# A change to a kernel

A Trainium2 kernel in raw Bass. Each change is traced through the code before it is run; then its result is given, and at the end why.

## The inputs

From the reference program:

~~~python
D_MODEL = 1024
BATCH = 1
SEQ = 1024
DEPTH = 2
DEC_BATCH = 8
DEC_SEQ = 1
PAST_LEN = 256
PAGE_SIZE = 128
N_A_LAYERS = DEPTH // 2
N_B_LAYERS = DEPTH - N_A_LAYERS
GROUP_SIZE = 16
N_GROUPS = D_MODEL // GROUP_SIZE
STATE_DIM = 64
N_HEADS = 8
HEAD_DIM = D_MODEL // N_HEADS // 2
ROT_DIM = HEAD_DIM // 4
ROPE_THETA = 500000.0
D_FF = ((8 * D_MODEL // 3 + 255) // 256) * 256
Q_BLOCK = 128
EPS = 1e-5
NEG = -1e30
kernel_name = "yoco_s5_diffattn_step"
~~~

The reference program's inputs, by name, type and shape:

~~~text
x_prompt: float32 [1, 1024, 1024]
x_sample: float32 [8, 1, 1024]
cache_k: float32 [20, 128, 8, 2, 64]
cache_v: float32 [20, 128, 8, 128]
state_ssm_re: float32 [1, 8, 64, 64]
state_ssm_im: float32 [1, 8, 64, 64]
page_table: int32 [8, 2]
mix_norm: float32 [2, 1024]
ffn_norm: float32 [2, 1024]
kv_norm: float32 [1024]
final_norm: float32 [1024]
ssm_a_re: float32 [1, 64, 64]
ssm_a_im: float32 [1, 64, 64]
ssm_log_dt: float32 [1, 64]
ssm_b_re: float32 [1, 64, 64, 16]
ssm_b_im: float32 [1, 64, 64, 16]
ssm_c_re: float32 [1, 64, 16, 64]
ssm_c_im: float32 [1, 64, 16, 64]
ssm_d: float32 [1, 1024]
glu_w_a: float32 [1, 1024, 1024]
glu_w_b: float32 [1, 1024, 1024]
w_q: float32 [1, 1024, 1024]
w_k: float32 [1024, 1024]
w_v: float32 [1024, 1024]
lambda_q1: float32 [1, 64]
lambda_k1: float32 [1, 64]
lambda_q2: float32 [1, 64]
lambda_k2: float32 [1, 64]
subln: float32 [1, 128]
w_o: float32 [1, 1024, 1024]
ffn_w_gate: float32 [2, 1024, 2816]
ffn_w_up: float32 [2, 1024, 2816]
ffn_w_down: float32 [2, 2816, 1024]
~~~

## The kernel

This version passes the check below. Parts that the changes do not touch are left out, as marked.

~~~python
import math
from contextlib import ExitStack
import numpy as np
import concourse.bass as bass
from concourse import mybir
F32 = mybir.dt.float32
F32R = mybir.dt.float32r
BF16 = mybir.dt.bfloat16
I32 = mybir.dt.int32
ALU = mybir.AluOpType
ACT = mybir.ActivationFunctionType
AXX = mybir.AxisListType.X
AXY = mybir.AxisListType.XY
ds = bass.ds
P = 128
DM = 1024
KT = DM // P
SEQ = 1024
NS = 8
T = SEQ + NS
NC = 3
CW = T // NC
TB = CW // 4
DFF = 2816
FT = DFF // P
NIT = FT // 2
NH = 8
HC = 16
HD = 64
ROT = 16
EPS = 1e-5
PAGE = 128
NPG = 2
NG = 64
ST = 64
L = 8
NB = SEQ // L
PAIRS = NG // 2
PARTS = 4
PP = PAIRS // PARTS
GP = NG // PARTS
KQ = KT // PARTS
NW = 9
NJ, NI = 16, 8
NN = NW + NJ + NI
BW = NS + NB
HW_ = NS + 1 + NB
UW = 2 * NS + NB
XCH = 8
LAM_INIT = 0.8 - 0.6 * math.exp(-0.3)
TWO_PI = 2.0 * math.pi
MAGIC = 12582912.0
# ... lines 53 to 56 left out
SIN_SCALE = 6.283185
PI_SCALE = 3.1415925
HALF_PI = 1.57079625
N_UNITS = 2 * KT + 2 * (3 * FT) + 3 * KT + KT
SEG1 = 108
U_GLU, U_FFN0 = 0, 2 * KT
U_KVQ = U_FFN0 + 3 * FT
U_O = U_KVQ + 3 * KT
U_FFN1 = U_O + KT
GL0, DN0, OP0 = 3, 8, 6
def build(nc, d):
    ctx = ExitStack()
    with ctx:
        top = [((nc.sbuf_base + 31) // 32) * 32]
        def place(name, shape, dt, at=None):
            size = int(np.prod(shape[1:])) * (2 if dt == BF16 else 4)
            size = (size + 31) // 32 * 32
            if at is None:
                at = top[0]
                top[0] += size
                return nc.alloc_sbuf_tensor_at(name, shape, dt, offset=at)
            off = at[0]
            at[0] += size
            assert at[0] <= at[1], (name, at)
            return nc.alloc_sbuf_tensor_at(name, shape, dt, offset=off)
        def sem(name):
            return ctx.enter_context(nc.semaphore(name))
        X_AT = top[0]
        X = place("X", [P, KT, T], F32)
        RAW_AT = top[0]
# ... lines 87 to 89 left out
        ident = place("ident", [P, P], F32)
# ... lines 91 to 111 left out
        kS = place("kS", [P, KT, NS], F32)
        vS = place("vS", [P, NH, NS], F32)
        dsc = place("dsc", [P, 16], F32)
        tmpd = place("tmpd", [P, 72], F32)
        ACT_AT = top[0]
        act_hi = place("act_hi", [P, KT, T], F32R)
        act_lo = place("act_lo", [P, KT, T], F32R)
        HID_AT = top[0]
        hid_hi = place("hid_hi", [P, 2, 2, T], F32R)
        hid_lo = place("hid_lo", [P, 2, 2, T], F32R)
        MISC_AT = top[0]
        END = nc.sbuf_usable_end
# ... lines 124 to 127 left out
        R = place("R", [P, T], F32, misc)
        gate = place("gate", [P, NC, CW], F32, misc)
        Z = nc.alloc_sbuf_tensor_at("Z", [P, KT, T], F32, offset=HID_AT)
        Y = nc.alloc_sbuf_tensor_at("Y", [P, KT, T], F32, offset=ACT_AT)
# ... lines 132 to 158 left out
        H = [place(f"H{i}", [P, 2, PP, HW_], F32, ra) for i in range(2)]
# ... lines 160 to 162 left out
        RT = place("RT", [P, PP, 2, P], F32, rb)
# ... lines 164 to 166 left out
        TM = place("TM", [P, PP, 2, P], F32, rb)
# ... lines 168 to 188 left out
        cosr = place("cosr", [P, T], F32, re_)
        sinr = place("sinr", [P, T], F32, re_)
        rf = [ACT_AT, HID_AT]
        kh = place("kh", [P, 2, 2, SEQ // 2], F32, rf)
        qd = place("qd", [P, 2, 2, SEQ], F32, rf)
        vT = nc.alloc_sbuf_tensor_at("vT", [P, 2, SEQ], F32, offset=RAW_AT)
        vtok = place("vtok", [P, 2, KT, P], F32, rf)
        prob = place("prob", [P, 2, 2, SEQ], F32, rf)
        wmix = place("wmix", [P, 2, SEQ], F32, rf)
        wT = place("wT", [P, 2, SEQ], F32, rf)
        O = nc.alloc_sbuf_tensor_at("O", [P, NH, KT, P], F32, offset=HID_AT)
        rq = [RAW_AT + 2 * 16384, RAW_AT + 2 * 16384 + 8192]
        osq = place("osq", [P, KT, P], F32, rq)
        sums = place("sums", [P, 2, NH * KT], F32, rq)
        esq = place("esq", [P, NH * KT], F32, rq)
        rg = [MISC_AT, END]
        kpg = place("kpg", [P, 2, DM], F32, rg)
        qb = place("qb", [P, 2, DM], F32, rg)
        stok = place("stok", [P, NPG, NS * HC], F32, rg)
        newl = place("newl", [P, NS, HC], F32, rg)
        p2 = place("p2", [P, 2 * P + 1], F32, rg)
        wtok = place("wtok", [P, 3, 64], F32, rg)
        wnew = place("wnew", [P, P], F32, rg)
        oS = nc.alloc_sbuf_tensor_at("oS", [P, NS, NH], F32, offset=HID_AT + NH * KT * P * 4)
        assert HID_AT + (NH * KT * P + NS * NH) * 4 <= MISC_AT
        oS2 = place("oS2", [P, NS, NH], F32, rg)
        qrow = place("qrow", [NS, HC, 8, 8], F32, rg)
        orow = qrow[:].rearrange("b c m j -> b (c m j)")
        wpad = nc.alloc_sbuf_tensor_at("wpad", [P, NPG, NS, NH, NS], F32, offset=RAW_AT + 8192)
        vpg = nc.alloc_sbuf_tensor_at("vpg", [P, 4, DM], F32, offset=MISC_AT)
        pair = [ctx.enter_context(nc.psum_tensor(f"pair{i}", [P, 1024], F32)) for i in range(4)]
        bank = [pair[i // 2][:, (i % 2) * 512:(i % 2) * 512 + 512] for i in range(8)]
        const0_in, const_in, b_loaded = sem("const0_in"), sem("const_in"), sem("b_loaded")
        x_in = [sem(f"x_in{n}") for n in range(NC)]
        w_in = [sem(f"w_in{r}") for r in range(4)]
        w_split, w_used = sem("w_split"), sem("w_used")
        w_hi_done = sem("w_hi_done")
        dve_chain, pool_chain, act_chain = sem("dve_chain"), sem("pool_chain"), sem("act_chain")
        nm_sq, nm_add, nm_ss, nm_std, nm_diag = sem("nm_sq"), sem("nm_add"), sem("nm_ss"), sem("nm_std"), sem("nm_diag")
        nm_bc, nm_r = sem("nm_bc"), sem("nm_r")
        at_tmp, at_hi, at_lo = sem("at_tmp"), sem("at_hi"), sem("at_lo")
        u_done = sem("u_done")
        xb_in = [sem(f"xb_in{j}") for j in range(XCH)]
        nb_sq, nb_ss, nb_std = sem("nb_sq"), sem("nb_ss"), sem("nb_std")
        s5_act = sem("s5_act")
        s5_pad = sem("s5_pad")
        s5_small = sem("s5_small")
        s5_zero = sem("s5_zero")
        s5_w, s5_g = sem("s5_w"), sem("s5_g")
        s5_sum, s5_sin, s5_sq, s5_cb, s5_sb = (sem(x) for x in ("s5_sum", "s5_sin", "s5_sq", "s5_cb", "s5_sb"))
        s5_bb, s5_bp = sem("s5_bb"), sem("s5_bp")
        s5_t, s5_rt, s5_k, s5_kc = (sem(x) for x in ("s5_t", "s5_rt", "s5_k", "s5_kc"))
        s5_v, s5_vs, s5_vsc, s5_h, s5_fin = (sem(x) for x in ("s5_v", "s5_vs", "s5_vsc", "s5_h", "s5_fin"))
        s5_y, s5_gelu = sem("s5_y"), sem("s5_gelu")
        s5_ti = sem("s5_ti")
# ... lines 244 to 265 left out
        op_ready, op_added = sem("op_ready"), sem("op_added")
        d_wp, d_row, d_ot = sem("d_wp"), sem("d_row"), sem("d_ot")
        on_r, on_p = sem("on_r"), sem("on_p")
        d_sc, d_hi, d_lo = sem("d_sc"), sem("d_hi"), sem("d_lo")
# ... lines 270 to 273 left out
        slots = [(tt % 4, tt in (0, 1, 2 * KT, 2 * KT + 1)) for tt in range(3 * KT)]
        n_out = [16 * sum(1 for s, r in slots if s == x and not r) for x in range(4)]
        def bc(ap, axis, shape):
            return ap.unsqueeze(axis).to_broadcast(shape)
        def by_bank(ap, w):
            return ap.rearrange("p (g b s) -> p g b s", g=2, s=64)[:, :, 0:w // 64]
        def by_key(ap):
            return ap.rearrange("p (b g s) -> p g b s", g=2, s=64)
        def cs(n):
            return slice(n * CW, (n + 1) * CW)
        def settle(eng):
            eng.sem_inc(passed, 1)
        class Chain:
            def __init__(self, eng, own, base=0, settle=False):
                self.eng, self.own, self.base, self.n, self.settle = eng, own, base, 0, settle
            def add(self, ins):
                self.n += 1
                ins.then_inc(self.own, 1)
            def sync(self):
                self.eng.wait_ge(self.own, self.base + self.n)
                if self.settle:
                    settle(self.eng)
            def step(self, ins):
                self.add(ins)
                self.sync()
        def attention_steps(eng, step):
            for v in range(NH * KT):
                step(v, v // KT, KT - 1 - v % KT)
        @block.sync
        def _(sp):
            def const(dst, src, late=1):
                n_const[late] += 16
                sp.dma_start(dst, src).then_inc(const_in if late else const0_in, 16)
# ... lines 307 to 310 left out
            for j in range(XCH):
# ... lines 312 to 314 left out
                if j == 0:
                    const(blk1[:], d["c_blk"])
                    const(ident[:], d["c_ident"])
                    const(negid[:], d["c_negid"])
                    const(d32[:], d["s_d"])
# ... lines 320 to 370 left out
            def load_units(first, last):
                with sp.Fori(0, (last - first) // 4) as b:
                    for r in range(4):
                        sp.wait_ge(w_split, b * 4 + (first + r - 3))
                        sp.dma_start(w_raw[:, r, :],
                                     d["w"][ds(b * 4 + (first + r), 1)].rearrange("o p n -> (o p) n")
                                     ).then_inc(w_in[r], 16)
# ... lines 378 to 385 left out
            def load_head(h, par):
                for g in range(2):
                    rows = slice(64 * g, 64 * g + 64)
                    for c in range(2):
                        sp.dma_start(kh[rows, par, 1 - c, :].rearrange("p (b s) -> p b s", s=64),
                                     k_v[ds(h * 2 + c, 1), :, 0:SEQ].rearrange("o p (b g s) -> (o p) b g s", g=2, s=64)[:, :, g]
                                     ).then_inc(hd_in[par], 16)
                        sp.dma_start(qd[rows, par, 1 - c, :],
                                     q_v[ds(h * 2 + c, 1), :, 0:SEQ].rearrange("o p t -> (o p) t")
                                     ).then_inc(hd_in[par], 16)
                sp.dma_start(vT[:, par, :], d["vt"][ds(h, 1), :, 0:SEQ].rearrange("o e t -> (o e) t")
                             ).then_inc(hd_in[par], 16)
            def load_keys(b, par):
                sp.wait_ge(d_red, b * 2 + 1)
                sp.dma_start(qb[:, par, :], d["qrow"][ds(b, 1), :].to_broadcast([P, DM])
                             ).then_inc(kpg_in[0], 16)
                for j in range(NPG):
                    page = sp.value_load(ptab[0:1, ds(b * 2 + j, 1)], min_val=0, max_val=d["n_pages"] - 1)
                    sp.dma_start(kpg[:, j, :], d["cache_k"][ds(page, 1)].rearrange("o p n -> (o p) n")
                                 ).then_inc(kpg_in[j], 16)
            for par in range(2):
                load_head(par, par)
            sp.wait_ge(d_qrow, 1)
            sp.dma_start(d["qrow"], qrow[:].rearrange("b c m j -> b (c m j)")).then_inc(d_qout, 16)
            sp.wait_ge(d_qout, 16)
            with sp.Fori(0, NH // 2 - 1) as hh:
# ... lines 412 to 418 left out
            def load_values(b, par):
                for j in range(NPG):
                    page = sp.value_load(ptab[0:1, ds(b * 2 + j, 1)], min_val=0, max_val=d["n_pages"] - 1)
                    sp.dma_start(vpg[:, 2 * par + j, :], d["cache_v"][ds(page, 1)].rearrange("o p n -> (o p) n")
                                 ).then_inc(vpg_in[2 * par + j], 16)
            def load_unit(u):
                sp.dma_start(w_raw[:, u % 4, :], d["w"][u]).then_inc(w_in[u % 4], 16)
            for par in range(2):
                load_values(par, par)
            sp.wait_ge(a_vt, NH)
            load_unit(SEG1)
            load_unit(SEG1 + 1)
# ... lines 431 to 446 left out
            def split(u, r, q, first):
                pool.wait_ge(w_in[r], q * 16 + 16)
                if not first:
                    pool.wait_ge(w_used, u - 2)
                    settle(pool)
                g.tensor_copy(w_hi[:, r, :], w_raw[:, r, :]).then_inc(w_hi_done, 1)
                pool.wait_ge(w_hi_done, u + 1)
                settle(pool)
                g.tensor_tensor(w_lo[:, r, :], w_raw[:, r, :], w_hi[:, r, :].bitcast(F32), ALU.subtract
                                ).then_inc(w_split, 1)
            def split_units(first, last):
                with pool.Fori(first // 4, last // 4) as b:
                    for r in range(4):
                        split(b * 4 + r, r, b, False)
# ... lines 461 to 486 left out
        def _(act):
            a = nc.scalar
            def square(v, i, k, n):
                if v or i >= 3:
                    act.wait_ge(nm_add, i + (24 * v - 2))
                a.activation(sq[:, n if v == 1 else i % 3, :], X[:, k, cs(n)], ACT.Square).then_inc(nm_sq, 1)
            def root(v, n):
                act.wait_ge(nm_ss, 3 * v + n + 1)
                a.activation(std[0:TB, n, :], bank[7][0:TB, 4 * n:4 * n + 4], ACT.Sqrt,
                             scale=1.0 / DM, bias=eps_t[0:TB, :]).then_inc(nm_std, 1)
            def row(v, n):
                act.wait_ge(nm_bc, 3 * v + n + 1)
                a.activation(R[:, cs(n)], bank[6][:, 0:CW], ACT.Copy).then_inc(nm_r, 1)
            def high(w, first, last):
                for i in range(first, last):
                    n, k = i // KT, i % KT
                    act.wait_ge(at_tmp, 24 * w + i + 1)
                    a.activation(act_hi[:, k, cs(n)], tmp[:, i % 4, :], ACT.Copy).then_inc(at_hi, 1)
            def norm_after(v, w, chunk):
                chunk(0)
# ... lines 507 to 535 left out
            def tables(q):
                CB, SB = CBs[q % 2], SBs[q % 2]
# ... lines 538 to 549 left out
            def padded(q):
                act.wait_ge(s5_bb, q + 1)
                if q == 0:
                    act.wait_ge(s5_pad, 1)
                if q >= 2:
                    act.wait_ge(s5_k, 2 * (q - 1))
                for g2 in range(2):
                    rows = slice(64 * g2, 64 * g2 + 64)
                    last = a.activation(bpad[rows, q % 2, :, :, g2, :], bbar[rows, q % 2, 0:2], ACT.Copy)
                last.then_inc(s5_bp, 1)
            def turned(q):
                if q:
                    act.wait_ge(s5_vs, q)
                for r in range(4):
                    act.wait_ge(s5_t, 4 * q + r + 1)
                    a.activation(RT[:, 2 * r:2 * r + 2, :, :].rearrange("p a c n -> p (a c n)"),
                                 bank[4 + r], ACT.Copy).then_inc(s5_rt, 1)
            def samples(q):
                act.wait_ge(s5_vs, q + 1)
                if q >= 2:
                    act.wait_ge(s5_h, 2 * (q - 1))
                a.activation(vsb[:, q % 2].rearrange("p a x b -> p (a x b)"), bank[7][:, 0:2 * PP * NS], ACT.Copy
                             ).then_inc(s5_vsc, 1)
            def kernel_out(q):
                if q:
                    act.wait_ge(t_in, 256 * q)
                for r in range(2):
                    act.wait_ge(s5_k, 2 * q + r + 1)
                    a.activation(Kc[:, 4 * r:4 * r + 4, :].rearrange("p a n -> p (a n)"), bank[4 + r][0:32, :], ACT.Copy
                                 ).then_inc(s5_kc, 1)
            def gelu(q):
                if q:
                    act.wait_ge(z_out, 144 * q)
                for r in range(8):
                    act.wait_ge(s5_y, 8 * q + r + 1)
                    a.activation(zblk[:].rearrange("p (a y) n -> p a y n", y=2)[:, 2 * (r // 2):2 * (r // 2) + 2, r % 2, :],
                                 bank[4 + r % 4][:, 0:2 * BW].rearrange("p (a n) -> p a n", a=2),
                                 ACT.Gelu_apprx_tanh).then_inc(s5_gelu, 1)
# ... lines 588 to 604 left out
            for k in range(KT):
                act.wait_ge(z_in[max(k // 2 - 1, 0)], 16)
                a.activation(act_hi[:, k, 0:SEQ].rearrange("p (b s) -> p b s", s=L),
                             Z[:, k, 0:SEQ].rearrange("p (s b) -> p b s", s=L), ACT.Copy)
                a.activation(act_hi[:, k, SEQ:T], Z[:, k, SEQ:T], ACT.Copy).then_inc(z_hi, 1)
            def glu(m, n):
                act.wait_ge(gl_ready, m * 3 + (n + 1))
                a.activation(gate[:, n, :], bank[2 * n + 1][:, 0:CW], ACT.Sigmoid).then_inc(gl_sig, 1)
                act.wait_ge(gl_done, m * 3 + (GL0 + n + 1))
                act.wait_ge(nm_add, m * 3 + (24 + n - 2))
                settle(act)
                a.activation(sq[:, n, :], X[:, ds(m, 1), cs(n)].rearrange("p o t -> p (o t)"), ACT.Square
                             ).then_inc(nm_sq, 1)
# ... lines 618 to 620 left out
            def ffn_gate(f, tile, base):
                t = tile % 2
                par = (tile // 2) % 2
                for n in range(NC):
                    i = base + (3 * tile + n)
                    act.wait_ge(gu_ready, i + 1)
                    a.activation(gate[:, n, :], bank[2 * n][:, 0:CW], ACT.Silu).then_inc(gu_silu, 1)
                    act.wait_ge(hid_tmp, i + 1)
                    a.activation(hid_hi[:, par, t, cs(n)], tmp[:, n, :], ACT.Copy).then_inc(hid_hi_s, 1)
            def ffn(f):
                for t in range(2):
                    ffn_gate(f, t, 66 * f)
                with act.Fori(0, (NIT - 1) // 2) as b:
                    for t in range(4):
                        ffn_gate(f, t + 2, b * 12 + 66 * f)
# ... lines 636 to 660 left out
            def rows_of(x):
                return x.rearrange("a m j t -> m a j t")
            for tt in range(3 * KT):
                if tt % 2 == 0:
# ... lines 665 to 669 left out
                    for n in range(NC):
                        act.wait_ge(kv_ready, 3 * p + n + 1)
                        for x in range(2):
                            a.activation(stage[:, slots[tt + x][0], cs(n)], bank[2 * n + x][:, 0:CW], ACT.Copy,
                                         scale=HD ** -0.5 if tt >= 2 * KT else 1.0).then_inc(kv_evicted, 1)
                        if p == KT - 1:
# ... lines 676 to 678 left out
                if not rot:
                    act.wait_ge(kv_evicted, 6 * (tt // 2) + 6)
                    act.dma_start(which[m], stage[:, slot, :]).then_inc(kv_out[slot], 16)
                    seen[slot] += 16
                if m == 2 and tt // KT != 1:
                    act.wait_ge(kv_roped, 1 + tt // (2 * KT))
                    for x in range(2):
                        act.dma_start(which[x], roped[:, x, :]).then_inc(rope_out, 16)
            act.wait_ge(d_qt, 1)
            a.activation(qrow[:].rearrange("b c m j -> b m c j"),
                         pair[3][0:NS, :].rearrange("b (m c j) -> b m c j", m=8, c=HC), ACT.Copy
                         ).then_inc(d_qrow, 1)
            act.wait_ge(lam_done, 1)
            a.activation(lamt[:, 2:4], lamt[:, 0:2], ACT.Exp).then_inc(act_chain, 1)
            def v_rows(h, par):
                act.wait_ge(a_vt, h + 1)
                a.activation(vtok[:, par].rearrange("p b e -> p (b e)"), pair[2][:], ACT.Copy).then_inc(a_v, 1)
            def evict(v):
                act.wait_ge(a_tr, v + 1)
                if v >= 2:
                    act.wait_ge(a_o, v - 1)
                n = (KT - v % KT) * P
                a.activation(wT[:, v % 2, 0:n], pair[2][:, 0:n], ACT.Copy).then_inc(a_wt, 1)
            def out(v):
                act.wait_ge(a_o, v + 1)
                a.activation(O[:, v // KT, KT - 1 - v % KT, :], bank[6 + v % 2][:, 0:P], ACT.Copy).then_inc(a_oc, 1)
            def out_squares(h):
                act.wait_ge(a_oc, KT * h + KT)
                if h:
                    act.wait_ge(a_rd, h)
                a.activation(osq[:], O[:, h], ACT.Square).then_inc(a_sq, 1)
            def step(v, h, i):
                w = (i + 1) * 64
                at = KT * h + i
                for x in range(2):
                    act.wait_ge(a_max, v * 2 + (x + 1))
                    if v >= 2:
                        act.wait_ge(a_mix, v - 1)
                    a.activation(by_key(prob[:, v % 2, x, 0:2 * w]), by_bank(pair[x][:], w), ACT.Exp, bias=nmx[:, v % 2, x:x + 1],
                                 accum_out=sums[:, x, at:at + 1]).then_inc(a_exp, 1)
                if v >= 2:
                    evict(v - 2)
                if v % KT == KT - 1 and h + 1 < NH:
                    v_rows(h + 1, (h + 1) % 2)
                if v >= 3:
                    out(v - 3)
                if h and v % KT == 2:
                    out_squares(h - 1)
                if v == 53:
                    rms(0, 48, 1)
            def rms(first, last, summed):
                act.wait_ge(on_sum, summed)
                a.activation(orst[:, first:last], oss[:, first:last], ACT.Sqrt).then_inc(on_std, 1)
            v_rows(0, 0)
            attention_steps(act, step)
            evict(62)
            evict(63)
            for v in (61, 62, 63):
                out(v)
            out_squares(NH - 1)
            act.wait_ge(d_s2, 1)
            a.activation(p2[:], bank[4][:, 0:2 * P + 1], ACT.Exp, bias=dsc[:, 0:1], accum_out=dsc[:, 1:2]
                         ).then_inc(d_p2, 1)
            def head_high(h):
                act.wait_ge(on_tr, h + 1)
                a.activation(act_hi[:, h, 0:SEQ], pair[h % 2][:], ACT.Copy, scale=gsub[:]).then_inc(on_hi, 1)
            head_high(0)
            act.wait_ge(d_w, 1)
            a.activation(wtok[:].rearrange("p a b -> p (a b)"), bank[5][:, 0:192], ACT.Copy).then_inc(d_wc, 1)
            head_high(1)
            rms(48, 64, 2)
            for h in range(2, NH):
                head_high(h)
            act.wait_ge(d_o, NS)
            a.activation(orow, pair[2][0:NS, :], ACT.Copy).then_inc(d_row, 1)
            act.wait_ge(d_ssq, 1)
            a.activation(oS2[:].rearrange("p b h -> p (b h)"), bank[7][:, 0:64], ACT.Sqrt, scale=1.0 / P,
                         bias=eps_t[:]).then_inc(d_rs, 1)
            act.wait_ge(d_fin, 1)
            a.activation(act_hi[:, :, SEQ:T].rearrange("p h b -> p b h"), oS[:], ACT.Copy).then_inc(d_hi, 1)
            def squares_of_pair(p, n):
                for x in range(2):
                    act.wait_ge(op_added, OP0 + 6 * p + 2 * n + x + 1)
                    square(3, 6 * p + 2 * n + x, 2 * p + x, n)
            for p in range(KT // 2 - 1):
                for n in range(NC):
                    squares_of_pair(p, n)
            norm_after(3, 3, lambda n: squares_of_pair(KT // 2 - 1, n))
            ffn(1)
            norm_after_down(1, 4, 0)
        @block.vector
        def _(dve):
            v_ = nc.vector
            def tt(out, a, b, op):
                return v_.tensor_tensor(out, a, b, op)
            def add_square(v, i, n, wait=None):
                dve.wait_ge(nm_sq, i + (24 * v + 1))
                if wait is not None:
                    dve.wait_ge(nm_add, wait)
                slot = n if v == 1 else i % 3
                tt(acc[:, n, :], acc[:, n, :], sq[:, slot, :], ALU.add).then_inc(nm_add, 1)
            def clear_sums(v):
                if v:
                    dve.wait_ge(nm_ss, 3 * v)
                c.step(v_.memset(acc[:], 0.0))
            def diagonal(v, n):
                dve.wait_ge(nm_std, 3 * v + n + 1)
                c.step(v_.reciprocal(rstd[0:TB, n, :], std[0:TB, n, :]))
                if v or n:
                    dve.wait_ge(nm_bc, 3 * v + n)
                for j in range(4):
                    last = v_.tensor_scalar(diag[:, j, :], ident[0:TB, 0:TB], rstd[0:TB, n, j:j + 1],
                                            None, ALU.mult)
                last.then_inc(nm_diag, 1)
            def scaled(out, k, n, g, sl=None, view=lambda x: x):
                cols = cs(n) if sl is None else sl
                return v_.scalar_tensor_tensor(out, view(X[:, k, cols]), gains[:, g, k:k + 1], view(R[:, cols]),
                                               ALU.mult, ALU.mult)
            def normalise(v, w, g, first, last):
                def low(i):
                    dve.wait_ge(at_hi, 24 * w + i + 1)
                    n, k = i // KT, i % KT
                    tt(act_lo[:, k, cs(n)], tmp[:, i % 4, :], act_hi[:, k, cs(n)].bitcast(F32), ALU.subtract
                       ).then_inc(at_lo, 1)
# ... lines 803 to 813 left out
            def norm_after(v, w, g, chunk):
                chunk(0)
                diagonal(v, 0)
                chunk(1)
                normalise(v, w, g, 0, 4)
                diagonal(v, 1)
                normalise(v, w, g, 4, 8)
                chunk(2)
                normalise(v, w, g, 8, 16)
                diagonal(v, 2)
                normalise(v, w, g, 16, 24)
# ... lines 825 to 827 left out
                def square(q):
                    add_square(v, q, q // 8, i0 + q if q % 8 else None)
# ... lines 830 to 904 left out
            def angles(q):
                pr = slice(q * PP, q * PP + PP)
                if q >= 2:
                    dve.wait_ge(s5_h, 2 * (q - 1))
                tt(CBs[q % 2][:], bc(sinT[:, pr, NW + NJ:NN], 3, S4), bc(sinT[:, pr, NW:NW + NJ], 2, S4), ALU.add
                   ).then_inc(s5_sum, 1)
            def sines(q):
                SB = SBs[q % 2]
                dve.wait_ge(s5_cb, q + 1)
                v_.scalar_tensor_tensor(SB[:], SB[:], 2.0, CBt[:], ALU.mult, ALU.mult).then_inc(s5_sb, 1)
# ... lines 915 to 949 left out
            def states(q):
                pr, Hq = slice(q * PP, q * PP + PP), H[q % 2]
                CB, SB = CBs[q % 2], SBs[q % 2]
# ... lines 953 to 996 left out
            def inputs(q):
                tt(ublk[q][:], ublk[q][:], bc(Rb[:], 1, [P, GP, UW]), ALU.mult).then_inc(u_done, 1)
# ... lines 999 to 1046 left out
            def glu(m, n, last=False):
                dve.wait_ge(gl_sig, m * 3 + (n + 1))
                if last and n == 2:
                    dve.wait_ge(at_lo, KT)
                tt(tmp[:, n, :], bank[2 * n][:, 0:CW], gate[:, n, :], ALU.mult).then_inc(gl_mul, 1)
                dve.wait_ge(gl_mul, m * 3 + (n + 1))
                x = X[:, ds(m, 1), cs(n)].rearrange("p o t -> p (o t)")
                tt(x, x, tmp[:, n, :], ALU.add).then_inc(gl_done, 1)
                dve.wait_ge(nm_add, m * 3 + (24 + n - 2))
                add_square(1, m * 3 + n, n)
# ... lines 1057 to 1062 left out
            def hidden(tile, base):
                for n in range(NC):
                    i = base + (3 * tile + n)
                    if tile:
                        dve.wait_ge(hid_lo_s, i - 2)
                    dve.wait_ge(gu_silu, i + 1)
                    tt(tmp[:, n, :], gate[:, n, :], bank[2 * n + 1][:, 0:CW], ALU.mult).then_inc(hid_tmp, 1)
                    dve.wait_ge(hid_hi_s, i + 1)
                    h = (slice(None), (tile // 2) % 2, tile % 2, cs(n))
                    tt(hid_lo[h], tmp[:, n, :], hid_hi[h].bitcast(F32), ALU.subtract).then_inc(hid_lo_s, 1)
            def down(base):
                for q in range(24):
                    dve.wait_ge(dn_ready, base + (q + 1))
                    x = X[:, q % 8, cs(q // 8)]
                    tt(x, x, bank[(6 + q) % 8][:, 0:CW], ALU.add).then_inc(dn_added, 1)
            def ffn(f, v, normal):
                hidden(0, 66 * f)
                hidden(1, 66 * f)
                with dve.Fori(0, (NIT - 1) // 2) as b:
                    for half in range(2):
                        hidden(2 + 2 * half, b * 12 + 66 * f)
                        hidden(3 + 2 * half, b * 12 + 66 * f)
                        down(b * 48 + (24 * half + 264 * f))
                norm_after_down(f, v, normal)
# ... lines 1087 to 1116 left out
            def row_max(v, x):
                dve.wait_ge(a_s, v * 2 + (x + 1))
                w = (KT - v % KT) * 64
                v_.tensor_reduce(nmx[:, v % 2, x:x + 1], pair[x].rearrange("p (g n) -> p g n", g=2)[:, :, 0:w], axis=AXY, op=ALU.max,
                                 negate=True).then_inc(a_max, 1)
            def out_sums(h):
                dve.wait_ge(a_sq, h + 1)
                v_.reduce_sum(oss[:, KT * h:KT * h + KT], osq[:], axis=AXX).then_inc(a_rd, 1)
            def mean_squares(first, last):
                dve.wait_ge(a_rd, last // KT)
                c.step(v_.scalar_tensor_tensor(esq[:, first:last], sums[:, 1, first:last], EPS, sums[:, 1, first:last],
                                               ALU.mult, ALU.mult))
                v_.scalar_tensor_tensor(oss[:, first:last], oss[:, first:last], 1.0 / P, esq[:, first:last], ALU.mult, ALU.add
                                        ).then_inc(on_sum, 1)
            def key_sums(b, j):
                dve.wait_ge(d_mul, b * 2 + (j + 1))
                v_.reduce_sum(stok[:, j, ds(b * HC, HC)], kpg[:, j, :].rearrange("p (c d) -> p c d", d=HD),
                              axis=AXX).then_inc(d_red, 1)
            def step(v, h, i):
                w = (i + 1) * 64
                at = KT * h + i
                if v + 1 < NH * KT:
                    row_max(v + 1, 0)
                dve.wait_ge(a_exp, v * 2 + 1)
                v_.reciprocal(rho[:, v % 2, :], sums[:, 0, at:at + 1]).then_inc(a_rho, 1)
                if v + 1 < NH * KT:
                    row_max(v + 1, 1)
                dve.wait_ge(a_exp, v * 2 + 2)
                dve.wait_ge(a_rho, v * 2 + 1)
                v_.scalar_tensor_tensor(rho[:, v % 2, :], sums[:, 1, at:at + 1], neglam, rho[:, v % 2, :],
                                        ALU.mult, ALU.mult).then_inc(a_rho, 1)
                dve.wait_ge(a_rho, v * 2 + 2)
                if v >= 2:
                    dve.wait_ge(a_tr, v - 1)
                v_.scalar_tensor_tensor(wmix[:, v % 2, 0:2 * w], prob[:, v % 2, 0, 0:2 * w], rho[:, v % 2, :],
                                        prob[:, v % 2, 1, 0:2 * w], ALU.mult, ALU.add).then_inc(a_mix, 1)
                if v % KT in (5, 6) and h + 1 < NH:
                    key_sums(h, v % KT - 5)
                if v in (58, 59):
                    key_sums(NS - 1, v - 58)
                if h and v % KT == 3:
                    out_sums(h - 1)
                if v == 52:
                    mean_squares(0, 48)
                if v == 54:
                    dve.wait_ge(on_std, 1)
                    v_.reciprocal(orst[:, 0:48], orst[:, 0:48]).then_inc(on_r, 1)
            row_max(0, 0)
            row_max(0, 1)
            attention_steps(dve, step)
            out_sums(NH - 1)
            mean_squares(48, 64)
            dve.wait_ge(d_smp, 24)
# ... lines 1170 to 1176 left out
            dve.wait_ge(d_p2, 1)
            c.add(v_.reciprocal(dsc[:, 3:4], dsc[:, 1:2]))
            c.step(v_.scalar_tensor_tensor(dsc[:, 4:5], evenodd[:, 1:2], neglam, evenodd[:, 0:1], ALU.mult, ALU.add))
            c.step(tt(dsc[:, 5:6], dsc[:, 3:4], dsc[:, 4:5], ALU.mult))
            c.step(v_.tensor_scalar(p2[:], p2[:], dsc[:, 5:6], None, ALU.mult))
            v_.tensor_scalar(wnew[:], ones[:], p2[:, 2 * P:2 * P + 1], None, ALU.mult).then_inc(d_p2n, 1)
            def head_low(h):
                dve.wait_ge(on_hi, h + 1)
                v_.scalar_tensor_tensor(act_lo[:, h, 0:SEQ], pair[h % 2][:], gsub[:],
                                        act_hi[:, h, 0:SEQ].bitcast(F32), ALU.mult, ALU.subtract).then_inc(on_lo, 1)
            head_low(0)
            dve.wait_ge(d_wc, 1)
            for j in range(NPG):
                W5 = [P, NS, NH, NS]
                last = tt(wpad[:, j], bc(wtok[:, j, :].rearrange("p (b h) -> p b h", b=NS), 3, W5),
                          bc(eye8[:].rearrange("p (b m) -> p b m", b=NS), 2, W5), ALU.mult)
            last.then_inc(d_wp, 1)
            head_low(1)
            dve.wait_ge(on_std, 2)
            c.step(v_.reciprocal(orst[:, 48:64], orst[:, 48:64]))
            for h in (6, 7):
                tt(O[:, h], O[:, h], bc(orst[:, 8 * h:8 * h + 8], 2, [P, KT, P]), ALU.mult).then_inc(on_w, 1)
            for h in range(2, NH):
                head_low(h)
            c.step(tt(oS[:], vS[:].rearrange("p h b -> p b h"),
                      wtok[:, 2, :].rearrange("p (b h) -> p b h", b=NS), ALU.mult))
            dve.wait_ge(d_ot, 1)
            c.step(tt(oS[:], oS[:], bank[6][:, 0:64].rearrange("p (h b) -> p b h", b=NS), ALU.add))
            tt(oS2[:], oS[:], oS[:], ALU.mult).then_inc(d_sq, 1)
            dve.wait_ge(d_rs, 1)
            c.step(v_.reciprocal(oS2[:], oS2[:]))
            c.step(tt(oS[:], oS[:], oS2[:], ALU.mult))
            v_.tensor_scalar(oS[:], oS[:], gsub[:], None, ALU.mult).then_inc(d_fin, 1)
            dve.wait_ge(d_hi, 1)
            tt(act_lo[:, :, SEQ:T].rearrange("p h b -> p b h"), oS[:],
               act_hi[:, :, SEQ:T].bitcast(F32).rearrange("p h b -> p b h"), ALU.subtract).then_inc(d_lo, 1)
            clear_sums(3)
            def out_pair(p, n):
                dve.wait_ge(op_ready, 3 * p + n + 1)
                for x in range(2):
                    o = X[:, 2 * p + x, cs(n)]
                    tt(o, o, bank[2 * n + x][:, 0:CW], ALU.add).then_inc(op_added, 1)
                for x in range(2):
                    i = 6 * p + 2 * n + x
                    dve.wait_ge(nm_add, 72 + i)
                    add_square(3, i, n)
            for p in range(KT // 2 - 1):
                for n in range(NC):
                    out_pair(p, n)
            norm_after(3, 3, 3, lambda n: out_pair(KT // 2 - 1, n))
            def final(first, last):
                for i in range(first, last):
                    n, k = i // KT, i % KT
                    dve.wait_ge(nm_r, 3 * 4 + n + 1)
                    scaled(Y[:, k, cs(n)], k, n, 5).then_inc(y_done, 1)
            ffn(1, 4, final)
        @block.tensor
        def _(pe):
            t_ = nc.tensor
            def mm(out, lhsT, rhs, start, stop):
                return t_.matmul(out, lhsT, rhs, start=start, stop=stop)
            def sums(v, n, items):
                pe.wait_ge(nm_add, 24 * v + items)
                if v or n:
                    pe.wait_ge(nm_std, 3 * v + n)
                for j in range(4):
                    last = mm(bank[7][0:TB, 4 * n + j:4 * n + j + 1], acc[:, n, j * TB:(j + 1) * TB],
                              ones[:, 0:1], True, True)
                last.then_inc(nm_ss, 1)
            def spread(v, n):
                pe.wait_ge(nm_diag, 3 * v + n + 1)
                if v or n:
                    pe.wait_ge(nm_r, 3 * v + n)
                for j in range(4):
                    last = mm(bank[6][:, j * TB:(j + 1) * TB], ones[0:TB, :], diag[:, j, :], True, True)
                last.then_inc(nm_bc, 1)
            def norm_beside(v, items):
                return ({(1, 0): lambda: sums(v, 0, items[0]), (1, 1): lambda: spread(v, 0),
                         (2, 0): lambda: sums(v, 1, items[1]), (2, 1): lambda: spread(v, 1)},
                        {(0, 0): lambda: sums(v, 2, 24), (0, 1): lambda: spread(v, 2)})
            def dense(out, slot, n, rhs_hi, rhs_lo, first=False):
                for k in range(KT):
                    wh, wl = (w[:, slot, k * P:(k + 1) * P] for w in (w_hi, w_lo))
                    ah, al = rhs_hi[:, k, cs(n)], rhs_lo[:, k, cs(n)]
                    ins = mm(out, wh, ah, k == 0, False)
                    if first and k == 0:
                        ins.then_inc(w_used, 1)
                    mm(out, wh, al, False, False)
                    last = mm(out, wl, ah, False, k == KT - 1)
                return last
            def pair_of_units(n, u, ready, beside={}, release=True):
                last = dense(bank[2 * n][:, 0:CW], u % 4, n, act_hi, act_lo, n == 0 and release)
                if n == NC - 1:
                    last.then_inc(w_used, 1)
                if (n, 0) in beside:
                    beside[n, 0]()
                dense(bank[2 * n + 1][:, 0:CW], (u + 1) % 4, n, act_hi, act_lo).then_inc(ready, 1)
                if (n, 1) in beside:
                    beside[n, 1]()
            pe.wait_ge(const0_in, n_const[0])
            pe.wait_ge(const_in, n_const[1])
            for j in range(XCH):
                pe.wait_ge(nb_sq, j + 1)
                for g in range(GP // 2):
                    last = mm(bank[6][:, 0:UW], blk1[:], sqb[:, j % 2, g, :], j == 0 and g == 0,
                              j == XCH - 1 and g == GP // 2 - 1)
                last.then_inc(nb_ss, 1)
            def inputs(q):
# ... lines 1285 to 1292 left out
                for r in range(4):
                    for x in range(4):
                        out = bank[4 + r][:, x * P:(x + 1) * P]
                        w0, w1 = (W[:, 2 * r + x // 2].rearrange("p n h -> p (n h)") for W in W_p[2 * (x % 2):2 * (x % 2) + 2])
                        mm(out, w0, ident[:], True, False)
                        last = mm(out, w1, ident[:] if x % 2 else negid[:], False, True)
                    last.then_inc(s5_t, 1)
                pe.wait_ge(u_done, q + 1)
# ... lines 1301 to 1370 left out
            def glu(i, half, beside={}):
                pe.wait_ge(w_split, i * 4 + (2 * half + 2))
                for n in range(NC):
                    pe.wait_ge(gl_done, i * 6 + (GL0 + 3 * half - 3 + n + 1))
                    pair_of_units(n, 2 * half, gl_ready, beside)
# ... lines 1376 to 1383 left out
                def gate_up(b, u, tile, spare, beside={}):
                    pe.wait_ge(w_split, b * 12 + (u + 2))
                    for n in range(NC):
                        if tile == 0:
                            pe.wait_ge(at_lo, 24 * w + 8 * n + 8)
                        else:
                            pe.wait_ge(hid_tmp, b * 12 + (hb + 3 * tile - 3 + n + 1))
                        if spare is not None:
                            pe.wait_ge(dn_added, b * 48 + (db + spare(n)))
                        pair_of_units(n, u, gu_ready, beside)
                def down(b, u, i):
                    pe.wait_ge(w_split, b * 12 + (u + 2))
                    for q in range(24):
                        n, j = q // 8, q % 8
                        if j == 0:
                            pe.wait_ge(hid_lo_s, b * 12 + (hb + 6 * i + 3 + n + 1))
                        if q >= 8:
                            pe.wait_ge(dn_added, b * 48 + (db + 24 * i + q - 7))
                        elif q >= 2:
                            pe.wait_ge(hid_tmp, b * 12 + (hb + 3 * (2 * i + 3) + (q - 2) // 2 + 1))
                        down_tile(bank[(6 + q) % 8][:, 0:CW], u, i, q)
# ... lines 1405 to 1443 left out
            def projections(b, x, w=0, beside={}):
                pe.wait_ge(w_split, b * 4 + (U_KVQ + x + 2))
                for n in range(NC):
                    if w:
                        pe.wait_ge(at_lo, 24 * w + 8 * n + 8)
                    if x >= 2:
                        pe.wait_ge(kv_evicted, b * 12 + (3 * (x - 2) + 2 * n + 2))
                    pair_of_units(n, U_KVQ + x, kv_ready, beside)
# ... lines 1452 to 1459 left out
            for m in range(KT):
                last = t_.transpose(pair[3][0:NS, m * P:(m + 1) * P], qS[:, m, :], ident[:])
                if m == 0:
                    last.then_inc(w_used, 1)
            last.then_inc(d_qt, 1)
            def values(h):
                pe.wait_ge(hd_in[h % 2], 144 * (h // 2 + 1))
                if h:
                    pe.wait_ge(a_wt, KT * h - 2)
                for kb in range(KT):
                    last = t_.transpose(pair[2][:, kb * P:(kb + 1) * P], vT[:, h % 2, kb * P:(kb + 1) * P], ident[:])
                last.then_inc(a_vt, 1)
            def scores(v, x):
# ... lines 1473 to 1479 left out
                for g in range(2):
                    rows = slice(64 * g, 64 * g + 64)
                    mm(bank[2 * x + g][:, 0:w], qd[rows, par, x, i * P:(i + 1) * P], kh[rows, par, x, 0:w], True, False)
                for g in range(2):
                    rows = slice(64 * g, 64 * g + 64)
                    last = mm(bank[2 * x + g][:, w - 64:w], identb[rows, :], maskb[rows, :], False, True)
                last.then_inc(a_s, 1)
            def outputs(v):
                h, i = v // KT, KT - 1 - v % KT
                pe.wait_ge(a_wt, v + 1)
                pe.wait_ge(a_v, h + 1)
                if v >= 2:
                    pe.wait_ge(a_oc, v - 1)
                for kb in range(i + 1):
                    last = mm(bank[6 + v % 2][:, 0:P], wT[:, v % 2, kb * P:(kb + 1) * P],
                              vtok[:, h % 2, kb, :], kb == 0, kb == i)
                last.then_inc(a_o, 1)
            def turn(v, vrows):
                pe.wait_ge(a_mix, v + 1)
                if v:
                    pe.wait_ge(a_wt, v)
                pe.wait_ge(a_v, vrows)
                for kb in range(KT - v % KT):
                    last = t_.transpose(pair[2][:, kb * P:(kb + 1) * P], wmix[:, v % 2, kb * P:(kb + 1) * P],
                                        ident[:])
                last.then_inc(a_tr, 1)
            def step(v, h, i):
                if v + 1 < NH * KT:
                    scores(v + 1, 0)
                    scores(v + 1, 1)
                turned = v % KT == KT - 1 and h + 1 < NH
                if turned:
                    values(h + 1)
                if v >= 1:
                    turn(v - 1, h + (2 if turned else 1))
                if v >= 2:
                    outputs(v - 2)
            pe.wait_ge(kv_evicted, 9 * KT)
            values(0)
            scores(0, 0)
            scores(0, 1)
            pe.wait_ge(d_qrow, 1)
            attention_steps(pe, step)
            turn(63, NH)
            outputs(62)
            outputs(63)
            pe.wait_ge(d_red, 2 * NS + 1)
            pe.wait_ge(d_new, 1)
            for j in range(NPG):
                t_.transpose(bank[4][:, j * P:(j + 1) * P], stok[:, j, :], ident[:])
            mm(bank[4][:, 2 * P:2 * P + 1], newl[:].rearrange("p b c -> p (b c)"), ones[:, 0:1], True, True
               ).then_inc(d_sc, 1)
            def head(h):
                if h < 6:
                    pe.wait_ge(on_p, h + 1)
                else:
                    pe.wait_ge(on_w, h - 5)
                if h >= 2:
                    pe.wait_ge(on_lo, h - 1)
                for i in range(KT):
                    last = t_.transpose(pair[h % 2][:, i * P:(i + 1) * P], O[:, h, i, :], ident[:])
                last.then_inc(on_tr, 1)
            def sample_values(b):
                for j in range(NPG):
                    pe.wait_ge(vpg_in[2 * (b % 2) + j], 16 * (b // 2) + 16)
                    for h in range(NH):
                        last = mm(pair[2][0:NS, h * P:(h + 1) * P], wpad[:, j, b, h, :],
                                  vpg[:, 2 * (b % 2) + j, h * P:(h + 1) * P],
                                  b == 0 and j == 0 and h % 4 == 0, b == NS - 1 and j == NPG - 1 and h % 4 == 3)
                last.then_inc(d_o, 1)
            head(0)
            head(1)
            pe.wait_ge(d_p2n, 1)
            for j in range(NPG):
                mm(bank[5][:, j * 64:(j + 1) * 64], p2[:, j * P:(j + 1) * P], pairsel[:], True, True)
            mm(bank[5][:, 128:192], wnew[:], pairsel[:], True, True).then_inc(d_w, 1)
            pe.wait_ge(d_wp, 1)
            for b in range(NS):
                sample_values(b)
                if b + 2 < NH:
                    head(b + 2)
            pe.wait_ge(d_row, 1)
            for h in range(NH):
                last = t_.transpose(bank[6][:, h * NS:(h + 1) * NS], orow[:, h * P:(h + 1) * P], ident[0:NS, 0:NS])
            last.then_inc(d_ot, 1)
            pe.wait_ge(d_sq, 1)
            mm(bank[7][:, 0:64], ones[:], oS2[:].rearrange("p b h -> p (b h)"), True, True).then_inc(d_ssq, 1)
            pe.wait_ge(on_lo, NH)
            pe.wait_ge(d_lo, 1)
            last_chunks, first_chunks = norm_beside(3, (20, 22))
            for p in range(KT // 2):
                pe.wait_ge(w_split, U_O + 2 * p + 2)
                for n in range(NC):
                    pe.wait_ge(op_added, OP0 + 6 * (p - 1) + 2 * n + 2)
                    pair_of_units(n, U_O + 2 * p, op_ready, last_chunks if p == KT // 2 - 1 else {}, p > 0)
            ffn(1, 3, first_chunks, 4)
            sums(4, 2, 24)
            spread(4, 2)
def constants():
    f = np.float32
    nvec = np.concatenate([np.arange(NW), L * np.arange(NJ), L * NJ * np.arange(NI)]).astype(f)
    p = np.arange(P)
    inv = (f(500000.0) ** (-np.arange(0, ROT, 2, dtype=f) / f(ROT))).astype(f)
    pos = np.concatenate([np.arange(SEQ), np.full(NS, NPG * PAGE)]).astype(f)
    ang = (pos[None, :] * inv[:, None]).astype(f).astype(np.float64)
    rows = p % 8
    r64, k64 = (p % 64)[:, None], np.arange(64)[None, :]
    return {
        "c_nvec": np.tile(nvec, (P, 1)),
        "c_ones": np.ones((P, P), f),
        "c_ident": np.eye(P, dtype=f),
        "c_blk": (p[:, None] // 16 == p[None, :] // 16).astype(f),
        "c_negid": -np.eye(P, dtype=f),
        "c_delta": np.tile(np.eye(16, dtype=f), (2, 1)),
        "c_identb": np.where(p[:, None] == P - 1, p[None, :] < 64, p[:, None] == p[None, :]).astype(f).astype(mybir.dt.np(BF16)),
        "c_maskb": np.where((k64 > r64) | (p[:, None] == P - 1), f(-1e30), f(0)).astype(mybir.dt.np(BF16)),
        "c_sel": (p[:, None] // 8 == np.arange(HC)[None, :]).astype(f),
        "c_pairsel": (((p // HC) * NH + (p % HC) // 2)[:, None] == np.arange(64)[None, :]).astype(f),
        "c_evenodd": np.stack([p % 2 == 0, p % 2 == 1], 1).astype(f),
        "c_eye8": np.tile(np.eye(NS, dtype=f).reshape(1, 64), (P, 1)),
# ... lines 1600 to 1603 left out
    def tiles(w):
        return w.reshape(KT, P, -1, P).transpose(2, 1, 0, 3).reshape(-1, P, DM)
    def by_rotation(w):
        return w.reshape(DM, HC, 8, 8).transpose(0, 2, 1, 3).reshape(DM, DM)
    def ffn(i):
        g, u, dn = tiles(gate[i]), tiles(up[i]), down[i].reshape(FT, P, DM)
        out = [g[0], u[0], g[1], u[1]]
        for it in range(NIT):
            if it + 1 < NIT:
                t = 2 * it + 2
                out += [g[t], u[t], g[t + 1], u[t + 1]]
            out += [dn[2 * it], dn[2 * it + 1]]
        return out
# ... lines 1617 to 1621 left out
def kernel(x_prompt, x_sample, cache_k, cache_v, state_ssm_re, state_ssm_im, page_table,
# ... lines 1623 to 1628 left out
    def np_(x):
        return np.asarray(x)
    def by_state(x):
        x = x.reshape((PAIRS, P) + x.shape[2:])
        return np.moveaxis(x, 1, 0)
    def by_pair(x):
        return x.reshape(PAIRS, 32).T
    def by_block(prompt, sample):
        rows = np.zeros((L, 16, NG, UW), np.float32)
        rows[0, :, :, 0:NS] = sample.reshape(NS, NG, 16).transpose(2, 1, 0)
        rows[L - 1, :, :, NS:2 * NS] = rows[0, :, :, 0:NS]
        rows[..., 2 * NS:] = prompt.reshape(NB, L, NG, 16)[:, ::-1].transpose(1, 3, 2, 0)
        return rows.reshape(P, NG, UW)
    are, aim, ldt = np_(ssm_a_re)[0], np_(ssm_a_im)[0], np_(ssm_log_dt)[0]
    arrays = {
# ... lines 1644 to 1655 left out
        "subln": np_(subln)[0][:, None],
        "page_table": np_(page_table).reshape(1, NS * NPG),
        "cache_k": np_(cache_k).reshape(-1, PAGE, DM),
        "cache_v": np_(cache_v).reshape(-1, PAGE, DM),
# ... lines 1660 to 1669 left out
    for name, a in arrays.items():
        feed[name] = np.ascontiguousarray(a)
        d[name] = nc.dram_tensor(name, a.shape, mybir.dt.from_np(a.dtype), kind="ExternalInput").ap()
    for name, shape in outs.items():
        d[name] = nc.dram_tensor(name, shape, F32, kind="ExternalOutput").ap()
    for name, shape in scratch.items():
        d[name] = nc.dram_tensor(name, shape, F32, kind="Internal").ap()
# ... lines 1677 to 1681 left out
    def states(x, n):
        return x.reshape(P, PAIRS, n).transpose(2, 1, 0).reshape(1, n, NG, ST)
# ... lines 1684 to 1687 left out
~~~

## The check

Each version is built for the chip and then run in the instruction-level simulator with its race detector on. The run must end, and the outputs must be finite and agree with the reference within bounds. A version can fail by a data race, a semaphore race, a deadlock, NaN or inf, wrong values, a read of memory that it has not written, or a refusal by the build. The simulator fills memory that was never written with NaN and refuses most reads of bytes that still belong to an earlier tile. The race detector takes semaphore waits and drains, with what follows from them, as order. Queue order serves between TensorE's matmuls and transposes, except in the row-tile case below; on another engine it does not order a compute instruction's write after an earlier compute instruction's read, whatever the distance. It also counts as data races, when nothing orders them, two engines on one PSUM bank and 32-partition quadrant, reads included; two matmuls from different row tiles of one tiling mode into one bank and quadrant; and two Pool instructions in which different Q7 cores both read or both write the same 16 partitions, the cores being counted from each operand's start partition. A wait on an engine's compute instruction covers its earlier compute instructions. Most reads of SBUF or PSUM bytes last written under another tensor's name are refused, padding included.

## Change 1, to the kernel above

~~~diff
--- before.py
+++ after.py
@@ -213,7 +213,7 @@
         assert HID_AT + (NH * KT * P + NS * NH) * 4 <= MISC_AT
         oS2 = place("oS2", [P, NS, NH], F32, rg)
         qrow = place("qrow", [NS, HC, 8, 8], F32, rg)
-        orow = qrow[:].rearrange("b c m j -> b (c m j)")
+        orow = stok[:].rearrange("p j s -> p (j s)")
         wpad = nc.alloc_sbuf_tensor_at("wpad", [P, NPG, NS, NH, NS], F32, offset=RAW_AT + 8192)
         vpg = nc.alloc_sbuf_tensor_at("vpg", [P, 4, DM], F32, offset=MISC_AT)
         pair = [ctx.enter_context(nc.psum_tensor(f"pair{i}", [P, 1024], F32)) for i in range(4)]
@@ -750,7 +750,9 @@
             for h in range(2, NH):
                 head_high(h)
             act.wait_ge(d_o, NS)
-            a.activation(orow, pair[2][0:NS, :], ACT.Copy).then_inc(d_row, 1)
+            for g in range(0, P, 32):
+                last = a.activation(orow[g:g + NS, :], pair[2][g:g + NS, 0:2 * P], ACT.Copy)
+            last.then_inc(d_row, 1)
             act.wait_ge(d_ssq, 1)
             a.activation(oS2[:].rearrange("p b h -> p (b h)"), bank[7][:, 0:64], ACT.Sqrt, scale=1.0 / P,
                          bias=eps_t[:]).then_inc(d_rs, 1)
@@ -1543,9 +1545,10 @@
                 for j in range(NPG):
                     pe.wait_ge(vpg_in[2 * (b % 2) + j], 16 * (b // 2) + 16)
                     for h in range(NH):
-                        last = mm(pair[2][0:NS, h * P:(h + 1) * P], wpad[:, j, b, h, :],
+                        g, c = 32 * (h % 4), (h // 4) * P
+                        last = mm(pair[2][g:g + NS, c:c + P], wpad[:, j, b, h, :],
                                   vpg[:, 2 * (b % 2) + j, h * P:(h + 1) * P],
-                                  b == 0 and j == 0 and h % 4 == 0, b == NS - 1 and j == NPG - 1 and h % 4 == 3)
+                                  b == 0 and j == 0 and h < 4, b == NS - 1 and j == NPG - 1 and h >= 4)
                 last.then_inc(d_o, 1)
             head(0)
             head(1)
@@ -1560,7 +1563,8 @@
                     head(b + 2)
             pe.wait_ge(d_row, 1)
             for h in range(NH):
-                last = t_.transpose(bank[6][:, h * NS:(h + 1) * NS], orow[:, h * P:(h + 1) * P], ident[0:NS, 0:NS])
+                g, c = 32 * (h % 4), (h // 4) * P
+                last = t_.transpose(bank[6][:, h * NS:(h + 1) * NS], orow[g:g + NS, c:c + P], ident[g:g + NS, g:g + NS])
             last.then_inc(d_ot, 1)
             pe.wait_ge(d_sq, 1)
             mm(bank[7][:, 0:64], ones[:], oS2[:].rearrange("p b h -> p (b h)"), True, True).then_inc(d_ssq, 1)
~~~

### Trace

1. The diff, hunk by hunk.
- Hunk 1: `orow` becomes a view of `stok`, shape [128, `NPG * NS * HC` = 256], in place of a view of `qrow`, shape [8, 1024].
- Hunk 2: ScalarE's single copy becomes four copies, `orow[g:g + NS, :]` from `pair[2][g:g + NS, 0:2 * P]`, for g = 0, 32, 64, 96. Only the last increments `d_row`.
- Hunk 3: `sample_values` writes head h to `pair[2][g:g + NS, c:c + P]`, with g = 32·(h % 4) and c = (h // 4)·128. `start` now holds for h < 4 and `stop` for h ≥ 4. All output lands in bank 4.
- Hunk 4: the eight transposes into `bank[6]` read `orow[g:g + NS, c:c + P]` and `ident[g:g + NS, g:g + NS]`.

2. Are the bytes of `stok` free when ScalarE writes `orow`?
- `key_sums` writes them under the name `stok`.
- The last printed reader is `t_.transpose(bank[4][:, j * P:(j + 1) * P], stok[:, j, :], ident[:])`. It precedes `sample_values` on TensorE, and ScalarE writes only after `act.wait_ge(d_o, NS)`. That wait covers TensorE's earlier instructions.
- Overlap with `vpg`: `vpg` spans 4·1024·4 = 16384 bytes from `MISC_AT`, exactly `kpg` plus `qb` (8192 each). `stok` begins at offset 16384, outside it.
- Lines 1170 to 1176 are left out and may touch `stok`. They precede VectorE's `d_p2n` increment, which TensorE waits for before `sample_values`, so they are ordered anyway.
- The written rows are 0–7, 32–39, 64–71 and 96–103, columns 0–255. The transposes read only those, under the same name.

3. Is bank 4 free for the new output?
- The old code wrote `pair[2][0:NS, ...]` across banks 4 and 5. The new code writes bank 4, columns 0–255, in all four quadrants.
- The previous user is ScalarE's Exp reading `bank[4][:, 0:2 * P + 1]`, which increments `d_p2`.
- The chain is `dve.wait_ge(d_p2, 1)`, then VectorE's increment of `d_wp`, then `pe.wait_ge(d_wp, 1)`. It covers all 128 partitions of that read.
- `head(b + 2)` writes `pair[0]` or `pair[1]`, banks 0–3, and does not touch bank 4.

4. Accumulation flags, run by hand.
- b = 0, j = 0, h = 0: partitions 0–7, columns 0–127, `start` true. It clears the bits of bank 4, quadrant 0.
- h = 1, 2, 3: partitions 32–39, 64–71 and 96–103, each with `start`, each clearing its own quadrant.
- h = 4: partitions 0–7, columns 128–255, `start` false. The bits there were cleared by h = 0, so it overwrites. h = 5, 6, 7 behave the same in quadrants 1–3.
- b = 0, j = 1 through b = 7, j = 1: no `start`, bits set, so every matmul adds.
- The Trainium skill, "PSUM — Partial Sum Buffer", gives this idiom: one first flag per bank and quadrant, with later groups on disjoint columns. It also states that groups in different quadrants are independent. The sums are right, with 16 contributions per head.

5. Do those matmuls collide with each other?
- `wpad[:, j, b, h, :]` is [128, 8] and `vpg[...]` is [128, 128], both starting at partition 0. All are one row tile.
- They differ only in column tile, and they write different quadrants. The check's row-tile rule needs different row tiles into one bank and quadrant, and neither condition holds.
- Output starts of 0, 32, 64 and 96 are 32-aligned tile positions.

6. ScalarE's four copies.
- Each reads 8 partitions × 256 fp32 of bank 4 and writes the same partitions of `stok`. The shapes agree at [8, 256], and PSUM to SBUF is legal for ScalarE.
- `d_o` reaches 8 after b = 7, so all writes to bank 4 are complete. The regions read were all written in step 4.
- The four writes are disjoint. The increment of `d_row` on the last covers the earlier three, and `pe.wait_ge(d_row, 1)` still expects 1.
- The preceding instruction, `head_high(7)`, reads `pair[1]` and shares nothing with them.
- TensorE next writes bank 4 in `pair_of_units` (n = 2), after `pe.wait_ge(d_row, 1)`.

7. The transposes, run by hand.
- h = 0: `orow[0:8, 0:128]`, `ident[0:8, 0:8]`, output `bank[6][:, 0:8]`.
- h = 1: `orow[32:40, 0:128]`, `ident[32:40, 32:40]`, output `bank[6][:, 8:16]`.
- h = 3: `orow[96:104, 0:128]`, output `bank[6][:, 24:32]`.
- h = 4: `orow[0:8, 128:256]`, output `bank[6][:, 32:40]`.
- h = 7: `orow[96:104, 128:256]`, output `bank[6][:, 56:64]`.
- The diagonal block of `np.eye(P)` is an 8×8 identity, and (g, c) match hunk 3. The values therefore land where `bank[6][:, 0:64].rearrange("p (h b) -> p b h", b=NS)` expects them.

8. Which array tiles do these transposes use?
- The Trainium skill, "TensorE: Matmul & The Clock Gate", states that the row position follows the operands' start partition in SBUF, and that a transpose is a matmul.
- Both operands have 8 partitions and start at g, so the row tiles run 0, 32, 64, 96, 0, 32, 64, 96. All eight have the same shape, hence one tiling mode.
- Every output spans partitions 0–127 of bank 6, so all four quadrants are shared by all eight.
- In the old code every transpose started at partition 0. That is one row tile, where queue order serves.

9. Does anything order h = 0 before h = 1?
- The only wait is `pe.wait_ge(d_row, 1)`, before the loop. The only increment is `last.then_inc(d_ot, 1)`, after it. No wait or drain stands between the transposes.
- The check accepts queue order between TensorE instructions except across row tiles.
- The columns are disjoint (0–7 against 8–15). The Trainium skill, "PSUM — Partial Sum Buffer", warns to guard by bank and quadrant rather than by address, and says different row tiles may not use one bank at once.
- h = 0 from row tile 0 and h = 1 from row tile 32 write bank 6 in the same quadrants, unordered. This is the conflict that the detector counts.

10. Remaining places.
- No semaphore count changes: `d_o` gets 8, `d_row` 1, `d_ot` 1, so no wait is left unmet.
- `qrow` loses a later writer, and nothing else printed read it as `orow`.
- No allocation grows.
- `scores` also uses two row tiles, but sends them to `bank[2 * x + g]`, a separate bank each. The new loop has no such separation.

11. Weighing. Steps 2 to 6 close: memory names, flags and values hold. A refusal by the build over a start at partition 96 is possible, but the positions are 32-aligned and no printed line shows such a refusal. The fault of step 9 is present on every schedule, and is met at the second transpose into `bank[6]`. The forecast is a data race, a PSUM bank conflict between row tiles.

Verdict before the run: it fails with a data race (chance of passing: 5 in 100).

### Result

The version failed with a data race.

~~~text
PsumBankConflict: PSUM bank conflict (core 0): PE WRITE(pair3) and the earlier PE WRITE(pair3) both use PSUM bank 6, partitions 0-31, and nothing orders them: the earlier instruction is PE instruction #9775 and engine PE is only synchronized with PE instructions through #9774. PSUM collision: two Tensor Engine matmuls from different row tiles (stationary operands at SBUF partitions 0 and 32, tiling mode 32x128) write the same PSUM bank quadrant (partitions 0-127 and 0-127) without ordering. The PE array runs different row tiles of one tiling mode concurrently; on trn2 this is NRT error 1004 (PSUM_COLLISION) at 4 or more fp32 columns per matmul and silently wrong sums at 1-2 columns.
Prior Instruction I-17187 :  PE Matmult wait:S[d_row]>=1 out=[dt.float32@pair3_set:[[1024, 128], [1, 8]]] in=[dt.float32@ident_53_set:[[128, 8], [1, 8]], dt.float32@stok_162_set:[[256, 8], [1, 128]]] start_tensor_calc=True stop_tensor_calc=True is_transpose=True tile_size=(32, 128) tile_position=(0, 0) 
Current Instruction I-17188 :  PE Matmult out=[dt.float32@pair3_set+8:[[1024, 128], [1, 8]]] in=[dt.float32@ident_53_set+4128:[[128, 8], [1, 8]], dt.float32@stok_162_set+8192:[[256, 8], [1, 128]]] start_tensor_calc=True stop_tensor_calc=True is_transpose=True tile_size=(32, 128) tile_position=(32, 0) 
~~~

## Trying a fix

Step 9 found this fault: PE #9775 (I-17187) is h = 0 at stationary partition 0, and I-17188 is h = 1 at 32, both writing bank 6. A repair needs one row tile: transpose all 128 rows of `orow`, half by half, and respace VectorE's read.

~~~diff
--- before.py
+++ after.py
@@ -1204,5 +1204,5 @@
                       wtok[:, 2, :].rearrange("p (b h) -> p b h", b=NS), ALU.mult))
             dve.wait_ge(d_ot, 1)
-            c.step(tt(oS[:], oS[:], bank[6][:, 0:64].rearrange("p (h b) -> p b h", b=NS), ALU.add))
+            c.step(tt(oS[:], oS[:], bank[6][:, 0:2 * P].rearrange("p (h s) -> p s h", s=32)[:, 0:NS], ALU.add))
             tt(oS2[:], oS[:], oS[:], ALU.mult).then_inc(d_sq, 1)
             dve.wait_ge(d_rs, 1)
@@ -1563,7 +1563,6 @@
                     head(b + 2)
             pe.wait_ge(d_row, 1)
-            for h in range(NH):
-                g, c = 32 * (h % 4), (h // 4) * P
-                last = t_.transpose(bank[6][:, h * NS:(h + 1) * NS], orow[g:g + NS, c:c + P], ident[g:g + NS, g:g + NS])
+            for c in range(0, 2 * P, P):
+                last = t_.transpose(bank[6][:, c:c + P], orow[:, c:c + P], ident[:])
             last.then_inc(d_ot, 1)
             pe.wait_ge(d_sq, 1)
~~~

Both transposes start at partition 0 with 128 rows, so queue order serves. Head h, sample b lands in column 128·(h // 4) + 32·(h % 4) + b = 32·h + b, which the new view reads. The risk is the wider read: the rows between the groups hold `key_sums` values, written under `stok` for all 256 columns and ordered by `d_red`; their transposed columns go unread. Counts stay unchanged, and 256 columns fit bank 6. A pass is very likely. Chance of passing: 92 in 100.

The patched version passed the check.

The run confirms that one row tile for both transposes cures the fault; the patched version was not run on a chip. "A repair needs one row tile" is too strong: waits, or a bank for each row tile, would also do. That rows between the groups still "hold `key_sums` values" guesses at lines 1170 to 1176. The patch gives up the 8-row transposes of hunk 4. `scores` already has separate banks.

## Why change 1 failed

The rule comes from the check: queue order serves between TensorE instructions except across row tiles, and different row tiles of one tiling mode may not write one bank and quadrant unordered. Before the change all eight transposes also went into `bank[6]`, but every operand started at partition 0, one row tile, where queue order serves.

The fault is one on a chip too: the Trainium skill, "PSUM — Partial Sum Buffer", reports error 1004 for such writes at four or more fp32 columns, and each transpose of the failing version writes 8. This kernel on a chip is not run.

The trace in hindsight. Step 9 decided it, on the row tiles worked out in step 8. Step 5 was wrong that the matmuls all write different quadrants and that neither condition of the rule holds: heads h and h + 4, and the same head for each b and j, write one bank and quadrant. Its conclusion stands, since all of them come from one row tile, where queue order serves. Step 2 rested on left-out lines 1170 to 1176, placing them before the increment of `d_p2n`, which the printed order supports. Step 10 drew on the printed lines of `scores` only. The doubt in step 11 about a build refusal at partition 96 is settled: the failing version was built and ran, and the patched version keeps that start in the matmuls and copies, though no longer in the transposes. It also keeps hunks 1 to 3, so the conclusions of steps 2 to 6 about them hold in the simulator.

To carry over. When a change moves the SBUF start partition of matmul or transpose operands, so that the row tiles may differ, list each instruction's row tile and its PSUM bank and quadrants. Different row tiles of one tiling mode need separate banks, separate quadrants of a bank, or a wait or an explicit drain between them, or the operands can be widened into one row tile; disjoint columns of one bank and quadrant do not suffice.
